# A change to a kernel

A Trainium2 kernel in Tile. Each change is traced through the code before it is run; then its result is given, and at the end why.

## The inputs

From the reference program:

~~~python
D_MODEL = 2048
BATCH = 1
SEQ = 256
DEPTH = 1
MIX_W = D_MODEL // 2
M_HEADS = 4
M_DH = MIX_W // M_HEADS
M_CONV = 4
M_CHUNK = 128
DA_HEADS = 8
DA_DH = MIX_W // (2 * DA_HEADS)
SB_HEADS = 8
SB_DH = MIX_W // SB_HEADS
Q_BLOCK = 128
N_BRANCH = 3
D_FF = ((8 * D_MODEL // 3 + 255) // 256) * 256
FF_CONV = 3
N_MOD = 6
EPS = 1e-6
IN_SIZES = (MIX_W, MIX_W, MIX_W, MIX_W, M_HEADS, M_HEADS,
            MIX_W, MIX_W, MIX_W,
            MIX_W, MIX_W, MIX_W,
            D_MODEL, D_MODEL, D_MODEL)
N_IN = sum(IN_SIZES)
kernel_name = "hybrid_mlstm_diffattn_stickbreak_convffn"
_drawn_inputs = setup_inputs
def setup_inputs(seed: int = 0) -> dict:
    key = jax.random.key(seed)
    ks = jax.random.split(key, 24)
    nrm = jax.random.normal
    L, D = DEPTH, D_MODEL
    return {
        "x": nrm(ks[0], (BATCH, SEQ, D), jnp.float32),
        "c": nrm(ks[1], (BATCH, D), jnp.float32),
        "w_ada": nrm(ks[2], (L, D, N_MOD * D), jnp.float32) * (0.5 * D ** -0.5),
        "b_ada": nrm(ks[3], (L, N_MOD * D), jnp.float32) * 0.02,
        "g_mix": 1.0 + 0.02 * nrm(ks[4], (L, D), jnp.float32),
        "g_ffn": 1.0 + 0.02 * nrm(ks[5], (L, D), jnp.float32),
        "w_in": nrm(ks[6], (L, D, N_IN), jnp.float32) * D ** -0.5,
        "b_gate_if": jnp.concatenate([0.1 * nrm(ks[7], (L, M_HEADS), jnp.float32),
                                      3.0 + 0.5 * nrm(ks[8], (L, M_HEADS), jnp.float32)], axis=-1),
        "w_mconv": nrm(ks[9], (L, M_CONV, 2 * MIX_W), jnp.float32) * M_CONV ** -0.5,
        "g_mout": 1.0 + 0.02 * nrm(ks[10], (L, M_HEADS, M_DH), jnp.float32),
        "g_dq": 1.0 + 0.02 * nrm(ks[11], (L, DA_DH), jnp.float32),
        "g_dk": 1.0 + 0.02 * nrm(ks[12], (L, DA_DH), jnp.float32),
        "lam_q1": 0.1 * nrm(ks[13], (L, DA_DH), jnp.float32),
        "lam_k1": 0.1 * nrm(ks[14], (L, DA_DH), jnp.float32),
        "lam_q2": 0.1 * nrm(ks[15], (L, DA_DH), jnp.float32),
        "lam_k2": 0.1 * nrm(ks[16], (L, DA_DH), jnp.float32),
        "g_dsub": 1.0 + 0.02 * nrm(ks[17], (L, 2 * DA_DH), jnp.float32),
        "w_branch": nrm(ks[18], (L, N_BRANCH, MIX_W, D), jnp.float32) * MIX_W ** -0.5,
        "w_out": nrm(ks[19], (L, D, D), jnp.float32) * D ** -0.5,
        "w_up": nrm(ks[20], (L, D, 2 * D_FF), jnp.float32) * D ** -0.5,
        "w_ffconv": nrm(ks[21], (L, FF_CONV, D_FF), jnp.float32) * FF_CONV ** -0.5,
        "w_down": nrm(ks[22], (L, D_FF, D), jnp.float32) * D_FF ** -0.5,
    }
def setup_inputs(seed=0):
    import zlib
    import numpy as np
    out = dict(_drawn_inputs(seed))
    spreads = {}
    factors = {'g_mix': 8.0,
     'g_ffn': 8.0,
     'g_mout': 8.0,
     'g_dq': 8.0,
     'g_dk': 8.0,
     'lam_q1': 8.0,
     'lam_k1': 8.0,
     'lam_q2': 8.0,
     'lam_k2': 8.0,
     'g_dsub': 8.0}
    for name, (base, spread) in spreads.items():
        noise = np.random.default_rng([zlib.crc32(name.encode()), seed]).standard_normal(out[name].shape)
        drawn = base * np.exp(spread * noise) if base else spread * noise
        out[name] = __import__('jax').numpy.asarray(drawn.astype(out[name].dtype))
    for name, factor in factors.items():
        out[name] = (out[name] * factor).astype(out[name].dtype)
    return out
~~~

## The kernel

This version passes the check below. Parts that the changes do not touch are left out, as marked.

~~~python
# ... lines 1 to 6 stand in the diff
from concourse.masks import make_identity
from concourse._compat import with_exitstack
F32 = mybir.dt.float32
F32R = mybir.dt.float32r
AF = mybir.ActivationFunctionType
ALU = mybir.AluOpType
AX = mybir.AxisListType
PSUM = bass.MemoryType.PSUM
P = 128
S = 256
NT = S // P
D = 2048
KD = D // P
MW = 1024
KM = MW // P
DFF = 5632
MH = 4
MDH = 256
HEADS = 8
EPS = 1e-6
LAM_INIT = 0.8 - 0.6 * math.exp(-0.3 * 0)
BIG = 3.0e38
C_MQ, C_MK, C_MV, C_MO = 0, 1024, 2048, 3072
C_IF = 4096
C_SQ, C_SK, C_SV = 7176, 8200, 9224
C_GM, C_GD, C_GS = 10248, 12296, 14344
# ... lines 33 to 39 left out
):
    nc = tc.nc
    x2d, out2d = x[0], out[0]
    w_ada, w_in, w_out, w_up, w_down = w_ada[0], w_in[0], w_out[0], w_up[0], w_down[0]
# ... lines 44 to 62 stand in the diff
    ident = const.tile([P, P], F32, name="ident")
# ... lines 64 to 69 stand in the diff
        nc.gpsimd.affine_select(out=m, in_=m, compare_op=cmp, fill=fill, base=0,
                                pattern=[[step, P]], channel_multiplier=chan)
        return m
    tri = masked("tri", 1.0, 0.0, 1, -1, ALU.is_gt)
    mstrict = masked("mstrict", 1.0, 0.0, -1, 1, ALU.is_gt)
    mcausal = masked("mcausal", 1.0, 0.0, -1, 1, ALU.is_ge)
    mdiff = masked("mdiff", BIG, -BIG, 1, -1, ALU.is_ge)
# ... lines 77 to 139 stand in the diff
            try:
                next(queue[0])
                done += 1
            except StopIteration:
                queue.popleft()
    def drain(queue):
        pump(queue, 1 << 30)
# ... lines 147 to 231 stand in the diff
    def split(hi, lo, src):
        A.copy(hi, src)
        V.tensor_tensor(lo, src, hi.bitcast(F32), ALU.subtract)
    hh = slots.tile([P, KD, S], F32R, tag="hh", name="hh")
    hl = slots.tile([P, KD, S], F32R, tag="hl", name="hl")
    hact = (lambda kt: hh[:, kt, :], lambda kt: hl[:, kt, :])
# ... lines 238 to 241 left out
        for tt in range(NT):
# ... lines 243 to 246 left out
    def norm_x(xt):
        ss = const.tile([P, NT], F32, name="ss1")
        sqd = slot(0, "sqd")
        for tt in range(NT):
            A.activation(sqd, xt[tt], AF.Square, accum_out=ss[:, tt:tt + 1])
        A.activation(ss, ss, AF.Sqrt, scale=1.0 / D, bias=eps_c)
        V.reciprocal(ss, ss)
        for tt in range(NT):
            A.activation(xt[tt], xt[tt], AF.Copy, scale=ss[:, tt:tt + 1])
        for k2 in range(KD // 2):
            pb = bank("pxt")
            for j in range(2):
                for tt in range(NT):
# ... lines 260 to 285 stand in the diff
        return lambda b: [(slice(0, 512), t[:, b * MW + ch * 512:b * MW + (ch + 1) * 512])]
    def dest_D(i):
        def f(b):
            pieces = []
            for lo_, hi_, t in ((0, 8, None), (8, 1032, dq), (1032, 2056, dk), (2056, 3080, dv)):
# ... lines 291 to 293 left out
                if t is None:
                    d = zif[:, b, s_:e_]
                else:
                    d = t[:, b * MW + s_ - lo_:b * MW + e_ - lo_]
# ... lines 298 to 305 stand in the diff
    for ch in range(2):
        first.append(("F", C_SK + ch * 512, 512, dest_F(skT, ch), 1.0))
    for ch in range(2):
# ... lines 309 to 359 stand in the diff
                A.activation(e4[:, j, :], e4[:, j, :], AF.Exp, scale=-1.0)
# ... lines 361 to 370 stand in the diff
                    V.tensor_tensor(sp[:, c0:c0 + P], sp[:, c0:c0 + P], mstrict, ALU.mult)
                yield
                pu = bank("pu")
                T.matmul(pu[:, 0:384], lhsT=tri, rhs=sp, start=True, stop=False)
# ... lines 375 to 379 left out
                yield
                po = bank("po")
                T.matmul(po[:, 0:S], lhsT=sv[:, h * P:(h + 1) * P], rhs=z[:, 0:S], start=True, stop=False)
                T.matmul(po[:, P:S], lhsT=sv[:, MW + h * P:MW + (h + 1) * P], rhs=z[:, 256:384], start=False, stop=True)
# ... lines 384 to 390 stand in the diff
            V.tensor_reduce(rs[:, i], sq.rearrange("p (t g d) -> p t g d", t=NT, d=64), AX.X, ALU.add)
            yield
        A.activation(rs, rs, AF.Sqrt, scale=1.0 / 64, bias=eps_c)
        V.reciprocal(rs, rs)
        yield
        qT, kT = slot(0, "qdT"), slot(1, "kdT")
        for i, (t, dst, g) in enumerate(((dq, qT, gdq_c), (dk, kT, gdk_c))):
# ... lines 398 to 403 left out
            for h2 in range(4):
                pb = bank("pdt")
                for j in range(2):
                    for tt in range(NT):
                        h = 2 * h2 + j
                        T.transpose(pb[:, j * S + tt * P:j * S + (tt + 1) * P],
# ... lines 410 to 416 stand in the diff
            sc, nm = [], tmp.tile([P, 2, 2], F32, tag="nm", name="nm")
            sm = tmp.tile([P, 2, 2], F32, tag="sm", name="sm")
            pcs = [bank("psc0"), bank("psc1")]
            for cc in range(2):
                cp = slice(cc * 64, cc * 64 + 64)
                T.matmul(pcs[cc][:, 0:P], lhsT=qT[cp, hs:hs + P], rhs=kT[cp, hs:hs + P], start=True, stop=True)
# ... lines 423 to 429 stand in the diff
                A.copy(t[:, P:S], pcs[cc][:, P:S])
                V.tensor_reduce(nm[:, cc, 0:1], t[:, 0:P], AX.X, ALU.max, negate=True)
                V.tensor_reduce(nm[:, cc, 1:2], t[:, P:384], AX.X, ALU.max, negate=True)
                sc.append(t)
# ... lines 434 to 441 left out
            for tt, cs in enumerate((slice(0, P), slice(P, 384))):
                V.tensor_scalar(a_[:, cs], a_[:, cs], sm[:, 0, tt:tt + 1], None, ALU.mult)
                V.scalar_tensor_tensor(a_[:, cs], sc[1][:, cs], sm[:, 1, tt:tt + 1], a_[:, cs], ALU.mult, ALU.add)
            yield
# ... lines 446 to 460 stand in the diff
        diff.out = (lambda kt: oh[:, kt, :], lambda kt: ol[:, kt, :])
        sq2 = slot(0, "dsq2")
        ro = const.tile([P, NT * HEADS], F32, name="ro")
        A.activation(sq2, od, AF.Square)
        V.tensor_reduce(ro, sq2.rearrange("p (g d) -> p g d", d=P), AX.X, ALU.add)
        yield
        A.activation(ro, ro, AF.Sqrt, scale=1.0 / P, bias=eps_c)
# ... lines 468 to 474 left out
    def to_features(tok, oh, ol, gcol):
        for h2 in range(KM // 2):
# ... lines 477 to 482 left out
            for j in range(2):
                h = 2 * h2 + j
                g = gcol(h)
                src = pb[:, j * S:(j + 1) * S]
# ... lines 487 to 489 left out
    def mlstm(mqT, mkT, sig):
# ... lines 491 to 505 left out
        A.activation(le, le, AF.Exp, scale=-1.0)
        A.activation(le, le, AF.Ln, bias=1.0)
# ... lines 508 to 523 left out
        a_c = const.tile([P, NT, MH], F32, name="a_c")
# ... lines 525 to 528 left out
        num = slot(0, "num")
        numv = num.rearrange("p (t h d) -> p t h d", t=NT, h=MH)
        den = const.tile([P, NT, MH], F32, name="den")
        ssq = const.tile([P, NT, MH], F32, name="ssq")
# ... lines 533 to 539 stand in the diff
            for c0 in (0, 256):
                V.tensor_tensor(ex[:, c0:c0 + P], ex[:, c0:c0 + P], mcausal, ALU.mult)
            yield
            psc = bank("psc")
# ... lines 544 to 568 left out
        A.activation(ssq, ssq, AF.Sqrt, scale=1.0 / MDH, bias=eps_c)
# ... lines 570 to 573 left out
        for tt in range(NT):
            for h in range(MH):
                V.scalar_tensor_tensor(numv[:, tt, h, :], numv[:, tt, h, :], ssq[:, tt, h:h + 1],
                                       sigv[:, tt, h, :], ALU.mult, ALU.mult)
            yield
        oh = slots.tile([P, KM, S], F32R, tag="s1", name="omh")
        ol = slots.tile([P, KM, S], F32R, tag="s2", name="oml")
# ... lines 581 to 639 stand in the diff
                for sft in (1, 2, 3):
                    V.scalar_tensor_tensor(yf[:, sft:S], src[:, 0:S - sft], wc(3 - sft), yf[:, sft:S],
                                           ALU.mult, ALU.add)
            for b in range(2):
                sg = wide("sg")
                yb = y[:, b * 512:(b + 1) * 512]
                A.activation(sg, yb, AF.Sigmoid)
                V.tensor_tensor(yb, yb, sg, ALU.mult)
# ... lines 648 to 677 stand in the diff
                k = 4 * ch + 2 * k2 + j
# ... lines 679 to 718 stand in the diff
                for sft in (1, 2):
                    V.scalar_tensor_tensor(yf[:, sft:S], src[:, 0:S - sft], wc(2 - sft), yf[:, sft:S],
                                           ALU.mult, ALU.add)
            for b in range(2):
                sg = wide("sg")
                A.activation(sg, y[b], AF.Sigmoid)
                V.tensor_tensor(y[b], y[b], sg, ALU.mult)
            tick()
# ... lines 727 to 733 stand in the diff
        drain(ada)
        act = (lambda kt: ath[kt // 8][:, kt % 8, :], lambda kt: atl[kt // 8][:, kt % 8, :])
        for n in range(4):
            acc = gemm("T", act, w_down, c0 * 512, n * 512, 512, 0, 4 * (c1 - c0))
# ... lines 738 to 744 stand in the diff
            tick()
_INS = ['x', 'c', 'w_ada', 'b_ada', 'g_mix', 'g_ffn', 'w_in', 'b_gate_if', 'w_mconv', 'g_mout', 'g_dq', 'g_dk',
        'lam_q1', 'lam_k1', 'lam_q2', 'lam_k2', 'g_dsub', 'w_branch', 'w_out', 'w_up', 'w_ffconv', 'w_down']
_OUTS = [((1, 256, 2048), 'float32')]
def kernel(**inputs):
# ... lines 750 to 756 left out
    for name in _INS:
        a = _np.ascontiguousarray(inputs[name])
        arrays[f"in_{name}_dram"] = a
        args.append(nc.dram_tensor(f"in_{name}_dram", a.shape, _mybir.dt.from_np(a.dtype), kind="ExternalInput").ap())
# ... lines 761 to 767 stand in the diff
    return got[0]
~~~

## The check

Each version is built for the chip and then run in the instruction-level simulator with its race detector on. The run must end, and the outputs must be finite and agree with the reference within bounds. A version can fail by a data race, a semaphore race, a deadlock, NaN or inf, wrong values, a read of memory that it has not written, or a refusal by the build. The simulator fills memory that was never written with NaN and refuses most reads of bytes that still belong to an earlier tile. Tile gives a tile its slot at its first write; tiles of one tag take their slots in the order in which the code first writes them, while other ready work may be reordered; a deadlock over slots is found when the kernel is built. The race detector takes semaphore waits and drains, with what follows from them, as order. Queue order serves between TensorE's matmuls and transposes, except in the row-tile case below; on another engine it does not order a compute instruction's write after an earlier compute instruction's read, whatever the distance. It also counts as data races, when nothing orders them, two engines on one PSUM bank and 32-partition quadrant, reads included; two matmuls from different row tiles of one tiling mode into one bank and quadrant; and two Pool instructions in which different Q7 cores both read or both write the same 16 partitions, the cores being counted from each operand's start partition. A wait on an engine's compute instruction covers its earlier compute instructions. Most reads of SBUF or PSUM bytes last written under another tensor's name are refused, padding included.

## Change 1, to the kernel above

~~~diff
--- before.py
+++ after.py
@@ -1,6 +1,6 @@
 import math
 from collections import deque
-from contextlib import ExitStack
+from contextlib import ExitStack, nullcontext
 import concourse.bass as bass
 import concourse.tile as tile
 from concourse import mybir
@@ -44,19 +44,23 @@
     w_branch = w_branch[0]
     const = ctx.enter_context(tc.tile_pool(name="const", bufs=1))
     slots = ctx.enter_context(tc.tile_pool(name="slots", bufs=1))
-    rawp = ctx.enter_context(tc.tile_pool(name="rawp", bufs=4))
-    hip = ctx.enter_context(tc.tile_pool(name="hip", bufs=2))
-    lop = ctx.enter_context(tc.tile_pool(name="lop", bufs=2))
-    accp = ctx.enter_context(tc.tile_pool(name="accp", bufs=2))
+    rawp = ctx.enter_context(tc.tile_pool(name="rawp", bufs=3))
+    adap = ctx.enter_context(tc.tile_pool(name="adap", bufs=3))
+    hip = ctx.enter_context(tc.tile_pool(name="hip", bufs=4))
+    lop = ctx.enter_context(tc.tile_pool(name="lop", bufs=4))
     tmp = ctx.enter_context(tc.tile_pool(name="tmp", bufs=2))
-    gp = ctx.enter_context(tc.tile_pool(name="gp", bufs=2, space=PSUM))
+    gp = ctx.enter_context(tc.tile_pool(name="gp", bufs=3, space=PSUM))
     mx = ctx.enter_context(tc.tile_pool(name="mx", bufs=4, space=PSUM))
-    def slot(i, name, n=2048):
+    adaps = ctx.enter_context(tc.tile_pool(name="adaps", bufs=1, space=PSUM))
+    def slot(i, name):
+        n = NT * MH * (MDH + 1) if i == 2 else 2048
         return slots.tile([P, n], F32, tag=f"s{i}", name=name)
     def bank(name):
         return mx.tile([P, 512], F32, tag="mx", name=name)
     def wide(name):
-        return tmp.tile([P, 512], F32, tag="wide", name=name, bufs=5)
+        return tmp.tile([P, 512], F32, tag="wide", name=name, bufs=3)
+    def sidewide(name):
+        return tmp.tile([P, 512], F32, tag="sidewide", name=name, bufs=4)
     def small(name):
         return tmp.tile([P, 256], F32, tag="small", name=name, bufs=3)
     V, A, T = nc.vector, nc.scalar, nc.tensor
@@ -64,6 +68,8 @@
     make_identity(nc, ident)
     ones = const.tile([P, P], F32, name="ones")
     nc.gpsimd.memset(ones, 1.0)
+    ones_r = const.tile([P, P], F32R, name="ones_r")
+    A.copy(ones_r, ones)
     def masked(name, base, fill, chan, step, cmp):
         m = const.tile([P, P], F32, name=name)
         nc.gpsimd.memset(m, base)
@@ -77,63 +83,70 @@
     eps_c = const.tile([P, 1], F32, name="eps_c")
     nc.gpsimd.memset(eps_c, EPS)
     rows = slot(2, "rows")
-    crow = rows[0:KD, 0:P]
+    crow, csig, rowsA = rows[0:KD, 0:P], rows[0:KD, P:2 * P], rows[0:80, 2 * P:3 * P]
     nc.sync.dma_start(crow, c[0].rearrange("(k p) -> k p", p=P))
-    rowsA = rows[0:43, 256:384]
+    A.activation(csig, crow, AF.Sigmoid)
+    b_rows = b_ada[0].rearrange("(k p) -> k p", p=P)
     nc.scalar.dma_start(rowsA[0:16], g_mix[0].rearrange("(k p) -> k p", p=P))
-    nc.scalar.dma_start(rowsA[16:32], g_ffn[0].rearrange("(k p) -> k p", p=P))
-    nc.scalar.dma_start(rowsA[32:40], g_mout[0].rearrange("h (k p) -> (h k) p", p=P))
-    nc.scalar.dma_start(rowsA[40:41], g_dsub)
-    for r in range(2):
-        nc.scalar.dma_start(rowsA[41:42, r * 64:(r + 1) * 64], g_dq)
-        nc.scalar.dma_start(rowsA[42:43, r * 64:(r + 1) * 64], g_dk)
-    rowsB = rows[0:64, 384:512]
-    nc.scalar.dma_start(rowsB, w_mconv[0].rearrange("j (k p) -> (j k) p", p=P))
-    NF = DFF // P
-    rowsC = rows[0:NF, 512:896].rearrange("k (j p) -> k j p", j=3)
-    nc.scalar.dma_start(rowsC, w_ffconv[0].rearrange("j (k p) -> k j p", p=P))
-    bif = const.tile([MH, 2], F32, name="bif")
-    nc.scalar.dma_start(bif, b_gate_if.rearrange("o (g h) -> h (o g)", h=MH))
-    lamv = rows[0:1, 896:1152].rearrange("o (v d) -> o v d", v=4)
-    for i, lv in enumerate((lam_q1, lam_k1, lam_q2, lam_k2)):
-        nc.scalar.dma_start(lamv[:, i, :], lv)
-    csig = rows[0:KD, P:2 * P]
-    A.activation(csig, crow, AF.Sigmoid)
+    nc.scalar.dma_start(rowsA[16:48], b_rows[0:32])
+    nc.scalar.dma_start(rowsA[48:80], b_rows[48:80])
     V.tensor_tensor(csig, csig, crow, ALU.mult)
     pc = bank("pc")
     T.transpose(pc[:, 0:KD], csig, ident[:KD, :KD])
-    ccol = const.tile([P, KD], F32, name="ccol")
-    V.tensor_copy(ccol, pc[:, 0:KD])
-    pv = bank("pv")
-    T.transpose(pv[:, 0:43], rowsA, ident[:43, :43])
-    T.transpose(pv[:, 43:107], rowsB, ident[:64, :64])
-    for j in range(3):
-        T.transpose(pv[:, 107 + 44 * j:151 + 44 * j], rowsC[:, j, :], ident[:NF, :NF])
-    cols = const.tile([P, 239], F32, name="cols")
-    A.copy(cols, pv[:, 0:239])
-    gmix_c, gffn_c = cols[:, 0:16], cols[:, 16:32]
-    gmout_c = cols[:, 32:40]
-    mconv_c = cols[:, 43:107]
-    ffconv_c = cols[:, 107:239]
-    gsub_c = const.tile([P, 1], F32, name="gsub_c")
-    V.tensor_scalar(gsub_c, cols[:, 40:41], 1.0 - LAM_INIT, None, ALU.mult)
-    gdq_c = const.tile([P, 1], F32, name="gdq_c")
-    V.tensor_scalar(gdq_c, cols[:, 41:42], 64.0 ** -0.5, None, ALU.mult)
-    gdk_c = cols[:, 42:43]
-    lp = rows[0:1, 1152:1280].rearrange("o (v d) -> o v d", v=2)
-    V.tensor_tensor(lp, lamv[:, 0::2, :], lamv[:, 1::2, :], ALU.mult)
-    ls = const.tile([1, 2], F32, name="ls")
-    V.tensor_reduce(ls, lp, AX.X, ALU.add)
-    A.activation(ls, ls, AF.Exp)
-    nl = const.tile([1, 1], F32, name="nl")
-    V.scalar_tensor_tensor(nl, ls[:, 1:2], -LAM_INIT, ls[:, 0:1], ALU.add, ALU.subtract)
-    plam = bank("plam")
-    T.matmul(plam[:, 0:1], lhsT=ones[0:1, :], rhs=nl, start=True, stop=True)
+    T.transpose(pc[:, KD:KD + 80], rowsA, ident[:80, :80])
+    colsA = const.tile([P, KD + 80], F32, name="colsA")
+    V.tensor_copy(colsA[:, 0:KD], pc[:, 0:KD])
+    V.tensor_copy(colsA[:, KD:KD + 80], pc[:, KD:KD + 80])
+    ccol, gmix_c = colsA[:, 0:16], colsA[:, 16:32]
+    bsh1_c, bsc1_c, bsh2_c, bsc2_c = (colsA[:, 32 + 16 * i:48 + 16 * i] for i in range(4))
+    for b_c in (bsc1_c, bsc2_c):
+        V.tensor_scalar(b_c, b_c, 1.0, None, ALU.add)
+    NF = DFF // P
+    cols = const.tile([P, 223], F32, name="cols")
+    gffn_c, gmout_c = cols[:, 0:16], cols[:, 16:24]
+    gsub_c, gdq_c, gdk_c = cols[:, 24:25], cols[:, 25:26], cols[:, 26:27]
+    mconv_c = cols[:, 27:91]
+    ffconv_c = cols[:, 91:223]
+    bif = const.tile([MH, 2], F32, name="bif")
     nlam = const.tile([P, 1], F32, name="nlam")
-    V.tensor_copy(nlam, plam[:, 0:1])
+    def late_vectors():
+        rows = slot(3, "rows2")
+        rowsB, rowsC = rows[0:27, 0:P], rows[0:64, P:2 * P]
+        rowsD = rows[0:NF, 2 * P:5 * P].rearrange("k (j p) -> k j p", j=3)
+        ld = nc.sync.dma_start
+        ld(rowsB[0:16], g_ffn[0].rearrange("(k p) -> k p", p=P))
+        ld(rowsB[16:24], g_mout[0].rearrange("h (k p) -> (h k) p", p=P))
+        ld(rowsB[24:25], g_dsub)
+        for r in range(2):
+            ld(rowsB[25:26, r * 64:(r + 1) * 64], g_dq)
+            ld(rowsB[26:27, r * 64:(r + 1) * 64], g_dk)
+        ld(rowsC, w_mconv[0].rearrange("j (k p) -> (j k) p", p=P))
+        ld(rowsD, w_ffconv[0].rearrange("j (k p) -> k j p", p=P))
+        ld(bif, b_gate_if.rearrange("o (g h) -> h (o g)", h=MH))
+        lamv = rows[0:1, 640:896].rearrange("o (v d) -> o v d", v=4)
+        for i, lv in enumerate((lam_q1, lam_k1, lam_q2, lam_k2)):
+            ld(lamv[:, i, :], lv)
+        pv = bank("pv")
+        T.transpose(pv[:, 0:27], rowsB, ident[:27, :27])
+        T.transpose(pv[:, 27:91], rowsC, ident[:64, :64])
+        for j in range(3):
+            T.transpose(pv[:, 91 + NF * j:91 + NF * (j + 1)], rowsD[:, j, :], ident[:NF, :NF])
+        A.copy(cols, pv[:, 0:223])
+        V.tensor_scalar(gsub_c, gsub_c, 1.0 - LAM_INIT, None, ALU.mult)
+        V.tensor_scalar(gdq_c, gdq_c, 64.0 ** -0.5, None, ALU.mult)
+        lp = rows[0:1, 896:1024].rearrange("o (v d) -> o v d", v=2)
+        V.tensor_tensor(lp, lamv[:, 0::2, :], lamv[:, 1::2, :], ALU.mult)
+        ls = const.tile([1, 2], F32, name="ls")
+        V.tensor_reduce(ls, lp, AX.X, ALU.add)
+        A.activation(ls, ls, AF.Exp)
+        nl = const.tile([1, 1], F32, name="nl")
+        V.scalar_tensor_tensor(nl, ls[:, 1:2], -LAM_INIT, ls[:, 0:1], ALU.add, ALU.subtract)
+        plam = bank("plam")
+        T.matmul(plam[:, 0:1], lhsT=ones[0:1, :], rhs=nl, start=True, stop=True)
+        V.tensor_copy(nlam, plam[:, 0:1])
     side = deque()
     ada = deque()
-    state = {"credit": 0.0, "side": 0.0}
+    state = {"ada": 0.0, "side": 0.0, "split": None, "load": None, "hold": None, "h": 0}
     def pump(queue, n):
         done = 0
         while queue and done < n:
@@ -147,85 +160,130 @@
     rates = {"ada": 0.0, "side": 1.0}
     def tick():
         for key, queue in (("ada", ada), ("side", side)):
-            state[key] = state.get(key, 0.0) + rates[key]
+            state[key] += rates[key]
             n = int(state[key])
             state[key] -= n
             pump(queue, n)
-    def ada_acc(col0):
-        acc = accp.tile([P, 512], F32, tag="acc", name=f"acc{col0}")
-        nc.gpsimd.memset(acc, 0.0)
-        nc.scalar.dma_start(acc[0:1, :], b_ada[0:1, col0:col0 + 512])
+    def ada_mac(accs, raw, kt0, nk):
+        for k in range(nk):
+            kt = kt0 + k
+            acc = accs[kt % len(accs)]
+            if kt < len(accs):
+                V.tensor_scalar(acc, raw[:, k, :], ccol[:, kt:kt + 1], None, ALU.mult)
+            else:
+                V.scalar_tensor_tensor(acc, raw[:, k, :], ccol[:, kt:kt + 1], acc, ALU.mult, ALU.add)
+    def partition_sums(acc):
+        pm = adaps.tile([P, 512], F32, tag="adaps", name="pm")
+        for k in range(4):
+            T.transpose(pm[:, k * P:(k + 1) * P], acc[:, k * P:(k + 1) * P], ident)
+        sums = tmp.tile([P, 4], F32, tag="sums", name="sums")
+        V.tensor_reduce(sums, pm.rearrange("p (k f) -> p k f", k=4), AX.X, ALU.add)
+        return sums
+    def ada_first(k0):
+        accs = [adap.tile([P, 512], F32, tag="acc", name="acc", bufs=2)]
+        if k0 == 0:
+            accs.append(sidewide("acc2"))
         for q in range(4):
             raw = rawp.tile([P, 4, 512], F32, tag="raw", name="raw")
-            nc.sync.dma_start(raw, w_ada[q * 512:(q + 1) * 512, col0:col0 + 512]
-                              .rearrange("(k p) f -> p k f", p=P))
-            for k in range(4):
-                kt = 4 * q + k
-                V.scalar_tensor_tensor(acc, raw[:, k, :], ccol[:, kt:kt + 1], acc, ALU.mult, ALU.add)
+            for i in range(2):
+                c0 = i * D + k0 * P
+                nc.sync.dma_start(raw[:, :, i * 256:(i + 1) * 256], w_ada[q * 512:(q + 1) * 512, c0:c0 + 256]
+                                  .rearrange("(k p) f -> p k f", p=P))
+            ada_mac(accs, raw, 4 * q, 4)
+            yield
+        if k0 == 0:
+            V.tensor_tensor(accs[0], accs[0], accs[1], ALU.add)
+        pm = partition_sums(accs[0])
+        ks = slice(k0, k0 + 2)
+        V.tensor_tensor(b1[:, ks], pm[:, 0:2], bsh1_c[:, ks], ALU.add)
+        V.tensor_tensor(a1[:, ks], pm[:, 2:4], bsc1_c[:, ks], ALU.add)
+        V.tensor_tensor(a1[:, ks], a1[:, ks], gmix_c[:, ks], ALU.mult)
+        make_h(k0, k0 + 2)
+    def ada_late(comp, g):
+        acc = adap.tile([P, 512], F32, tag="acc", name="acc", bufs=2)
+        c0 = comp * D + g * 512
+        for q in range(8):
+            raw = adap.tile([P, 2, 512], F32, tag="ada", name="araw")
+            with tc.issue_after(state["load"].ins):
+                nc.sync.dma_start(raw, w_ada[q * 256:(q + 1) * 256, c0:c0 + 512].rearrange("(k p) f -> p k f", p=P))
+            with tc.issue_after(state["split"].ins):
+                ada_mac([acc], raw, 2 * q, 2)
             yield acc
-    def ada_columns(comp, g):
-        for acc in ada_acc(comp * D + g * 512):
-            yield None
-        pm = bank("pm")
-        for k in range(4):
-            T.matmul(pm[:, k:k + 1], lhsT=acc[:, k * P:(k + 1) * P], rhs=ones[:, 0:1], start=True, stop=True)
-        yield pm
-    def ada_scale_shift(sh, sc, g, gcol, a_c, b_c):
-        for pm in ada_columns(sc, g):
-            yield
-        V.scalar_tensor_tensor(a_c[:, 4 * g:4 * g + 4], pm[:, 0:4], 1.0, gcol[:, 4 * g:4 * g + 4], ALU.add, ALU.mult)
-        for pm in ada_columns(sh, g):
-            yield
-        V.tensor_copy(b_c[:, 4 * g:4 * g + 4], pm[:, 0:4])
+    def ada_columns(comp, bcol, dst, gcol=None):
+        for g in range(4):
+            for acc in ada_late(comp, g):
+                yield
+            pm = partition_sums(acc)
+            ks = slice(4 * g, 4 * g + 4)
+            V.tensor_tensor(dst[:, ks], pm[:, 0:4], bcol[:, ks], ALU.add)
+            if gcol is not None:
+                V.tensor_tensor(dst[:, ks], dst[:, ks], gcol[:, ks], ALU.mult)
     def ada_row(comp, dst):
         for g in range(4):
-            for acc in ada_acc(comp * D + g * 512):
+            for acc in ada_late(comp, g):
                 yield
-            pr = bank("pr")
-            T.matmul(pr, lhsT=ones, rhs=acc, start=True, stop=True)
+            br = adap.tile([P, 2, 512], F32, tag="ada", name="br")[:, 0, :]
+            c0 = comp * D + g * 512
+            nc.gpsimd.dma_start(br[0:1, :], b_ada[0:1, c0:c0 + 512])
+            V.tensor_tensor(acc[0:1, :], acc[0:1, :], br[0:1, :], ALU.add)
+            pr = adaps.tile([P, 512], F32, tag="adaps", name="pr")
+            parts = adap.tile([P, 2, 512], F32R, tag="ada", name="parts")
+            split(parts[:, 0, :], parts[:, 1, :], acc)
+            for i in range(2):
+                T.matmul(pr, lhsT=ones_r, rhs=parts[:, i, :], start=i == 0, stop=i == 1)
             A.copy(dst[:, g * 512:(g + 1) * 512], pr)
     a1 = const.tile([P, KD], F32, name="a1")
     b1 = const.tile([P, KD], F32, name="b1")
     a2 = const.tile([P, KD], F32, name="a2")
     b2 = const.tile([P, KD], F32, name="b2")
-    def weights(rows, n):
-        raw = rawp.tile([P, 4, 512], F32, tag="raw", name="raw")
-        nc.sync.dma_start(raw[:, :, :n], rows.rearrange("(k p) f -> p k f", p=P))
-        hi = hip.tile([P, 4, 512], F32R, tag="hi", name="hi")
-        lo = lop.tile([P, 4, 512], F32R, tag="lo", name="lo")
-        A.copy(hi[:, :, :n], raw[:, :, :n])
-        V.tensor_tensor(lo[:, :, :n], raw[:, :, :n], hi[:, :, :n].bitcast(F32), ALU.subtract)
-        return hi, lo
-    def gemm(orient, act, W, row0, col0, n, kt0, kt1, last_evac=None, mov0=0):
-        acc = gp.tile([P, 2, 512], F32, tag="gp", name="gp")
+    def weights(rows, nk, n, hold=None):
+        if nk == 2:
+            raw = adap.tile([P, 2, 512], F32, tag="ada", name="raw2")
+        else:
+            raw = rawp.tile([P, 4, 512], F32, tag="raw", name="raw")
+        state["load"] = nc.sync.dma_start(raw[:, :nk, :n], rows.rearrange("(k p) f -> p k f", p=P))
+        his, los = [], []
+        for k0 in range(0, nk, 2):
+            hi = hip.tile([P, 2, 512], F32R, tag="hi", name="hi")
+            lo = lop.tile([P, 2, 512], F32R, tag="lo", name="lo")
+            A.copy(hi[:, :, :n], raw[:, k0:k0 + 2, :n])
+            with tc.issue_after(hold.ins) if hold else nullcontext():
+                state["split"] = V.tensor_tensor(lo[:, :, :n], raw[:, k0:k0 + 2, :n], hi[:, :, :n].bitcast(F32),
+                                                 ALU.subtract)
+            his.append(hi)
+            los.append(lo)
+        return his, los
+    def gemm(orient, act, W, row0, col0, n, kt0, kt1, hold=None):
+        acc = [gp.tile([P, 512], F32, tag="gp", name="gp") for _ in range(2)]
         ah, al = act
+        started, left = set(), {}
+        nt = 2 if orient == "T" else n // P
+        per = 1 if orient == "T" else 2
+        def mms(t, ks, s0, wh, wl):
+            if orient == "T":
+                o, sl = acc[t][:, :n], slice(t * P, (t + 1) * P)
+            else:
+                o, sl = acc[t // 2][:, (t % 2) * S:(t % 2 + 1) * S], slice(t * P, (t + 1) * P)
+            for w, acts in ((wh, (ah, al)), (wl, (ah,))):
+                for k in ks:
+                    wk = w[k // 2][:, k % 2, :]
+                    for a in acts:
+                        b = t // per
+                        start = b not in started
+                        started.add(b)
+                        kw = dict(start=start, stop=s0 + k == kt1 - 1 and w is wl, skip_group_check=True)
+                        if orient == "T":
+                            T.matmul(o, lhsT=a(s0 + k)[:, sl], rhs=wk[:, :n], **kw)
+                        else:
+                            T.matmul(o, lhsT=wk[:, sl], rhs=a(s0 + k), **kw)
         for s0 in range(kt0, kt1, 4):
+            nk = min(4, kt1 - s0)
             r0 = row0 + s0 * P
-            wh, wl = weights(W[r0:r0 + 512, col0:col0 + n], n)
-            first, last = s0 == kt0, s0 + 4 >= kt1
-            if orient == "T":
-                for tt in range(NT):
-                    o = acc[:, tt, :n]
-                    ts = slice(tt * P, (tt + 1) * P)
-                    for k in range(4):
-                        kt = s0 + k
-                        T.matmul(o, lhsT=ah(kt)[:, ts], rhs=wh[:, k, :n], start=first and k == 0, stop=False)
-                        T.matmul(o, lhsT=al(kt)[:, ts], rhs=wh[:, k, :n], start=False, stop=False)
-                    for k in range(4):
-                        T.matmul(o, lhsT=ah(s0 + k)[:, ts], rhs=wl[:, k, :n], start=False,
-                                 stop=last and k == 3)
-            else:
-                for f in range(n // P):
-                    o = acc[:, f // 2, (f % 2) * S:(f % 2 + 1) * S]
-                    fs = slice(f * P, (f + 1) * P)
-                    for k in range(4):
-                        kt = s0 + k
-                        T.matmul(o, lhsT=wh[:, k, fs], rhs=ah(kt), start=first and k == 0 and f % 2 == 0,
-                                 stop=False, skip_group_check=True)
-                        T.matmul(o, lhsT=wh[:, k, fs], rhs=al(kt), start=False, stop=False, skip_group_check=True)
-                    for k in range(4):
-                        T.matmul(o, lhsT=wl[:, k, fs], rhs=ah(s0 + k), start=False,
-                                 stop=last and k == 3, skip_group_check=True)
+            wh, wl = weights(W[r0:r0 + nk * P, col0:col0 + n], nk, n, hold if s0 > kt0 else None)
+            last = s0 + nk >= kt1
+            for ks in ([range(nk)] if last else [range(k0, k0 + 2) for k0 in range(0, nk, 2)]):
+                for t in range(nt):
+                    mms(t, ks, s0, wh, wl)
             if not last:
                 tick()
         return acc
@@ -260,26 +318,21 @@
                     k = 2 * k2 + j
                     T.transpose(pb[:, j * S + tt * P:j * S + (tt + 1) * P], xt[tt][:, k * P:(k + 1) * P], ident)
             A.copy(xnT[k2 // 4][:, (k2 % 4) * 512:(k2 % 4 + 1) * 512], pb)
-    def make_h(g):
-        for k in range(4):
-            kt = 4 * g + k
+    def make_h(kt0, kt1):
+        for kt in range(kt0, kt1):
             t = small("ht")
             V.tensor_scalar(t, xnT_k(kt), a1[:, kt:kt + 1], b1[:, kt:kt + 1], ALU.mult, ALU.add)
             split(hh[:, kt, :], hl[:, kt, :], t)
-    ada_groups = [ada_scale_shift(0, 1, g, gmix_c, a1, b1) for g in range(4)]
-    next(ada_groups[0])
+        state["h"] = kt1
     xt = load_x()
-    for _ in range(3):
-        next(ada_groups[0])
+    h0 = ada_first(0)
+    next(h0)
     norm_x(xt)
-    for _ in ada_groups[0]:
+    for _ in h0:
         pass
-    make_h(0)
-    sqT, skT, sv = slot(0, "sqT"), slot(1, "skT"), slot(2, "sv")
+    sqT, skT, sv = slot(0, "sqT"), slot(1, "skT"), slot(2, "sv")[:, 0:2048]
     dq, dk, dv = slot(5, "dq"), slot(6, "dk"), slot(7, "dv")
     zif = const.tile([P, NT, 8], F32, name="zif")
-    mv = slots.tile([P, NT, MH, MDH + 1], F32, tag="s10", name="mv")
-    nc.gpsimd.memset(mv[:, :, :, MDH:MDH + 1], 1.0)
     def dest_F(t, ch):
         return lambda b: [(slice(0, 512), t[:, ch * 1024 + b * 512:ch * 1024 + (b + 1) * 512])]
     def dest_T(t, ch):
@@ -298,8 +351,7 @@
                 pieces.append((slice(s_ - i * 440, e_ - i * 440), d))
             return pieces
         return f
-    def dest_V(ch):
-        return lambda b: [(slice(0, 512), mv[:, b, 2 * ch:2 * ch + 2, 0:MDH])]
+    NE = 12
     first = []
     for ch in range(2):
         first.append(("F", C_SQ + ch * 512, 512, dest_F(sqT, ch), 128.0 ** -0.5))
@@ -309,51 +361,56 @@
         first.append(("T", C_SV + ch * 512, 512, dest_T(sv, ch), 1.0))
     for i in range(7):
         first.append(("T", C_IF + 440 * i, 440, dest_D(i), 1.0))
-    for ch in range(2):
-        first.append(("T", C_MV + ch * 512, 512, dest_V(ch), 1.0))
     def shaped(src, dst):
         return src.rearrange("p (a b) -> p a b", a=dst.shape[1]) if len(dst.shape) == 3 else src
-    def partial(ci, kt0, kt1):
+    def partial(ci, kt0, kt1, on_pool=True):
         orient, col0, n, dest, scale = first[ci]
+        while state["h"] < kt1:
+            pump(ada, 1)
         acc = gemm(orient, hact, w_in, 0, col0, n, kt0, kt1)
         for b in range(2):
+            if kt0 and on_pool:
+                t = wide("part")
+                A.activation(t[:, :n], acc[b][:, :n], AF.Copy, scale=scale)
             for cs, d in dest(b):
-                src = shaped(acc[:, b, cs], d)
                 if kt0 == 0:
-                    A.activation(d, src, AF.Copy, scale=scale)
+                    A.activation(d, shaped(acc[b][:, cs], d), AF.Copy, scale=scale)
+                elif on_pool:
+                    nc.gpsimd.tensor_tensor(d, d, shaped(t[:, cs], d), ALU.add)
                 else:
-                    V.scalar_tensor_tensor(d, src, scale, d, ALU.mult, ALU.add)
+                    V.scalar_tensor_tensor(d, shaped(acc[b][:, cs], d), scale, d, ALU.mult, ALU.add)
         tick()
+    ada.extend(ada_first(k0) for k0 in range(2, KD, 2))
+    rates["ada"] = 0.4
+    for ci in range(10):
+        partial(ci, 0, 2)
+    for ci in range(10):
+        partial(ci, 2, 4)
+    with tc.issue_after(state["load"].ins):
+        late_vectors()
     rates["ada"] = 0.8
-    ada.append(ada_groups[1])
-    for ci in range(10):
+    for ci in range(10, 13):
         partial(ci, 0, 4)
+    for ci in range(13):
+        partial(ci, 4, 8)
+    for ci in range(NE):
+        partial(ci, 8, 12)
     drain(ada)
-    make_h(1)
-    ada.extend([ada_groups[2], ada_groups[3]])
-    for ci in range(10):
-        partial(ci, 4, 8)
-    for ci in range(10, 15):
-        partial(ci, 0, 8)
-    drain(ada)
-    make_h(2)
-    make_h(3)
-    rates["ada"] = 0.0
     def stick():
         oh = slots.tile([P, KM, S], F32R, tag="s3", name="osh")
         ol = slots.tile([P, KM, S], F32R, tag="s4", name="osl")
         stick.out = (lambda kt: oh[:, kt, :], lambda kt: ol[:, kt, :])
-        e8, z8 = slot(8, "e8"), slot(9, "z8")
-        for b0 in range(0, HEADS, 4):
+        ez = slot(9, "ez")
+        for b0 in range(0, HEADS, 2):
             zs = []
-            e4 = e8[:, 0:1536].rearrange("p (j t) -> p j t", j=4)
-            for j in range(4):
+            e4 = ez[:, 0:768].rearrange("p (j t) -> p j t", j=2)
+            for j in range(2):
                 h = b0 + j
                 pz = bank("pz")
                 hs = h * S
                 T.matmul(pz[:, 0:256], lhsT=skT[:, hs:hs + P], rhs=sqT[:, hs:hs + S], start=True, stop=True)
                 T.matmul(pz[:, 256:384], lhsT=skT[:, hs + P:hs + S], rhs=sqT[:, hs + P:hs + S], start=True, stop=True)
-                z = z8[:, j * 384:(j + 1) * 384]
+                z = ez[:, 768 + j * 384:768 + (j + 1) * 384]
                 V.tensor_copy(z, pz[:, 0:384])
                 zs.append(z)
                 A.activation(e4[:, j, :], z, AF.Abs)
@@ -361,10 +418,10 @@
                 yield
             A.activation(e4, e4, AF.Ln, bias=1.0)
             yield
-            for j in range(4):
+            for j in range(2):
                 h = b0 + j
                 z = zs[j]
-                sp = wide("sp")[:, 0:384]
+                sp = sidewide("sp")[:, 0:384]
                 V.scalar_tensor_tensor(sp, z, 0.0, e4[:, j, :], ALU.max, ALU.add)
                 V.scalar_tensor_tensor(z, z, 0.0, e4[:, j, :], ALU.min, ALU.subtract)
                 for c0 in (0, 256):
@@ -384,7 +441,7 @@
                 split(oh[:, h, :], ol[:, h, :], po[:, 0:S])
                 yield
     def diff():
-        sq = slot(2, "dsq")
+        sq = slot(2, "dsq")[:, 0:2048]
         rs = const.tile([P, 2, NT, 16], F32, name="rs")
         for i, t in enumerate((dq, dk)):
             A.activation(sq, t, AF.Square)
@@ -410,7 +467,7 @@
                                     t[:, tt * MW + h * P:tt * MW + (h + 1) * P], ident)
                 A.activation(dst[:, h2 * 512:(h2 + 1) * 512], pb, AF.Copy, scale=g)
                 yield
-        od = slot(2, "od")
+        od = slot(2, "od")[:, 0:2048]
         odv = od.rearrange("p (t h d) -> p t h d", t=NT, h=HEADS)
         for h in range(HEADS):
             hs = h * S
@@ -423,7 +480,7 @@
                 T.matmul(pcs[cc][:, P:384], lhsT=qT[cp, hs + P:hs + S], rhs=kT[cp, hs:hs + S], start=True, stop=True)
             md = mdiff.unsqueeze(1).broadcast_to([P, 2, P])
             for cc in range(2):
-                t = wide("dsc")[:, 0:384]
+                t = sidewide("dsc")[:, 0:384]
                 tv3 = t.rearrange("p (b s) -> p b s", s=P)
                 pv3 = pcs[cc][:, 0:384].rearrange("p (b s) -> p b s", s=P)
                 V.tensor_tensor(tv3[:, 0::2, :], pv3[:, 0::2, :], md, ALU.min)
@@ -446,15 +503,14 @@
             pa = bank("pa")
             for b in range(3):
                 T.transpose(pa[:, b * P:(b + 1) * P], a_[:, b * P:(b + 1) * P], ident)
-            aT = wide("aT")[:, 0:384]
+            aT = sidewide("aT")[:, 0:384]
             A.copy(aT, pa[:, 0:384])
             yield
-            po = bank("pod")
             v_ = lambda st: dv[:, st * MW + h * P:st * MW + (h + 1) * P]
-            T.matmul(po[:, 0:P], lhsT=aT[:, 0:P], rhs=v_(0), start=True, stop=True)
-            T.matmul(po[:, P:S], lhsT=aT[:, P:256], rhs=v_(0), start=True, stop=False)
-            T.matmul(po[:, P:S], lhsT=aT[:, 256:384], rhs=v_(1), start=False, stop=True)
-            A.copy(odv[:, :, h, :], po[:, 0:S].rearrange("p (t d) -> p t d", t=NT))
+            T.matmul(pa[:, 0:P], lhsT=aT[:, 0:P], rhs=v_(0), start=True, stop=True)
+            T.matmul(pa[:, P:S], lhsT=aT[:, P:256], rhs=v_(0), start=True, stop=False)
+            T.matmul(pa[:, P:S], lhsT=aT[:, 256:384], rhs=v_(1), start=False, stop=True)
+            A.copy(odv[:, :, h, :], pa[:, 0:S].rearrange("p (t d) -> p t d", t=NT))
             yield
         oh = slots.tile([P, KM, S], F32R, tag="s6", name="odh")
         ol = slots.tile([P, KM, S], F32R, tag="s7", name="odl")
@@ -533,7 +589,7 @@
         for h in range(MH):
             pm_ = bank("pmb")
             T.matmul(pm_[:, 0:S], lhsT=sel[:, h, :], rhs=M, start=True, stop=True)
-            ex = wide("ex")[:, 0:384]
+            ex = sidewide("ex")[:, 0:384]
             V.tensor_scalar(ex[:, 0:S], pm_[:, 0:S], a_c[:, 0, h:h + 1], 0.0, ALU.subtract, ALU.max)
             V.tensor_scalar(ex[:, S:384], pm_[:, P:S], a_c[:, 1, h:h + 1], 0.0, ALU.subtract, ALU.max)
             A.activation(ex, ex, AF.Exp, scale=-1.0)
@@ -581,59 +637,76 @@
         mlstm.out = (lambda kt: oh[:, kt, :], lambda kt: ol[:, kt, :])
         yield from to_features(num, oh, ol, lambda h: gmout_c[:, h:h + 1])
     mg = []
+    def mg_of(ch, b):
+        return mg[ch // 2][:, (ch % 2) * 1024 + b * 512:(ch % 2) * 1024 + (b + 1) * 512]
+    def gates(col_g, ch, dst):
+        acc = gemm("F", hact, w_in, 0, col_g + ch * 512, 512, 0, KD)
+        for b in range(2):
+            A.activation(dst(ch, b), acc[b], AF.Sigmoid)
+        tick()
     def branch(bi, col_g, act, order):
         for ch in range(4):
-            acc = gemm("F", hact, w_in, 0, col_g + ch * 512, 512, 0, KD)
-            sg = [wide("sg"), wide("sg")]
-            for b in range(2):
-                A.activation(sg[b], acc[:, b, :], AF.Sigmoid)
-            tick()
+            if order == 0:
+                sg = [mg_of(ch, 0), mg_of(ch, 1)]
+            else:
+                sg = [wide("sg"), wide("sg")]
+                gates(col_g, ch, lambda c_, b: sg[b])
             accb = gemm("F", act, w_branch[bi], 0, ch * 512, 512, 0, KM)
             for b in range(2):
-                d = mg[ch // 2][:, (ch % 2) * 1024 + b * 512:(ch % 2) * 1024 + (b + 1) * 512]
-                sgb = sg[b]
-                if order == 0:
-                    V.tensor_tensor(d, accb[:, b, :], sgb, ALU.mult)
-                else:
-                    V.tensor_tensor(sgb, accb[:, b, :], sgb, ALU.mult)
-                    V.tensor_tensor(d, d, sgb, ALU.add)
+                d = mg_of(ch, b)
+                V.tensor_tensor(sg[b], accb[b], sg[b], ALU.mult)
+                if order:
+                    V.tensor_tensor(d, d, sg[b], ALU.add)
                 if order == 2:
                     h0 = (ch % 2) * 4 + 2 * b
                     split(mgh[ch // 2][:, h0:h0 + 2, :], mgl[ch // 2][:, h0:h0 + 2, :],
                           d.rearrange("p (a t) -> p a t", a=2))
             tick()
-    rates["ada"] = 0.36
-    gt1 = [None]
-    gt2 = [None]
+    rates["ada"] = 0.0
     def ada_rest():
-        for g in range(4):
-            yield from ada_scale_shift(3, 4, g, gffn_c, a2, b2)
-        gt1[0] = slot(10, "gt1", NT * MH * (MDH + 1))
-        yield from ada_row(2, gt1[0])
-    for ci in range(15):
-        partial(ci, 8, 16)
+        yield from ada_columns(3, bsh2_c, b2)
+        yield from ada_columns(4, bsc2_c, a2, gffn_c)
+    ada.append(ada_rest())
+    rates["side"] = 2.4
+    for ci in range(13):
+        partial(ci, 12 if ci < NE else 8, 16, on_pool=False)
         if ci == 5:
             side.append(stick())
+    rates["side"] = 2.0
+    rates["ada"] = 0.9
+    mg.append(slot(8, "mg0"))
+    for ch in range(2):
+        gates(C_GS, ch, mg_of)
     drain(side)
-    mg += [slot(8, "mg0"), slot(9, "mg1")]
-    rates["side"] = 3.0
-    ada.append(ada_rest())
+    mg.append(slot(9, "mg1"))
     side.append(diff())
+    rates["side"] = 3.4
+    for ch in range(2, 4):
+        gates(C_GS, ch, mg_of)
     branch(2, C_GS, stick.out, 0)
     drain(side)
     sig = slot(5, "sig")
+    rates["ada"] = 1.2
     for ch in range(2):
         acc = gemm("T", hact, w_in, 0, C_MO + ch * 512, 512, 0, KD)
         for tt in range(NT):
-            A.activation(sig[:, tt * MW + ch * 512:tt * MW + (ch + 1) * 512], acc[:, tt, :], AF.Sigmoid)
+            A.activation(sig[:, tt * MW + ch * 512:tt * MW + (ch + 1) * 512], acc[tt], AF.Sigmoid)
+        tick()
+    mv = slots.tile([P, NT, MH, MDH + 1], F32, tag="s2", name="mv")
+    nc.gpsimd.memset(mv[:, :, :, MDH:MDH + 1], 1.0)
+    for ch in range(2):
+        acc = gemm("T", hact, w_in, 0, C_MV + ch * 512, 512, 0, KD)
+        for tt in range(NT):
+            A.copy(mv[:, tt, 2 * ch:2 * ch + 2, 0:MDH], acc[tt].rearrange("p (h d) -> p h d", h=2))
         tick()
     mqT, mkT = slot(3, "mqT"), slot(4, "mkT")
+    rates["ada"] = 0.2
     for t, col0, f0 in ((mqT, C_MQ, 0), (mkT, C_MK, 8)):
         for ch in range(2):
             acc = gemm("F", hact, w_in, 0, col0 + ch * 512, 512, 0, KD)
             y = t[:, ch * 1024:(ch + 1) * 1024]
             for f in range(4):
-                src = acc[:, f // 2, (f % 2) * S:(f % 2 + 1) * S]
+                src = acc[f // 2][:, (f % 2) * S:(f % 2 + 1) * S]
                 yf = y[:, f * S:(f + 1) * S]
                 wc = lambda j: mconv_c[:, j * 16 + f0 + ch * 4 + f:j * 16 + f0 + ch * 4 + f + 1]
                 A.activation(yf, src, AF.Copy, scale=wc(3))
@@ -648,30 +721,47 @@
             tick()
     side.append(mlstm(mqT, mkT, sig))
     rates["side"] = 2.0
+    rates["ada"] = 0.9
     branch(1, C_GD, diff.out, 1)
     drain(side)
     mgh = [slots.tile([P, 8, S], F32R, tag=f"s{i}", name=f"mgh{i}") for i in (3, 4)]
     mgl = [slots.tile([P, 8, S], F32R, tag=f"s{i}", name=f"mgl{i}") for i in (5, 6)]
-    x2 = [slot(0, "x2a"), slot(7, "x2b")]
-    for tt in range(NT):
-        nc.scalar.dma_start(x2[tt], x2d[tt * P:(tt + 1) * P, :])
+    gt1 = slot(0, "gt1")
+    ada.append(ada_row(2, gt1))
+    rates["ada"] = 1.4
     branch(0, C_GM, mlstm.out, 2)
     drain(ada)
+    x2 = [slot(1, "x2a")[:, 0:D], slot(2, "x2b")[:, 0:D]]
+    for tt in range(NT):
+        nc.gpsimd.dma_start(x2[tt], x2d[tt * P:(tt + 1) * P, :])
     mact = (lambda kt: mgh[kt // 8][:, kt % 8, :], lambda kt: mgl[kt // 8][:, kt % 8, :])
     xT = [slot(8, "xTa"), slot(9, "xTb")]
     ss2 = const.tile([P, NT, 4], F32, name="ss2")
+    r2 = const.tile([P, NT], F32, name="r2")
     for ch in range(4):
         acc = gemm("T", mact, w_out, 0, ch * 512, 512, 0, KD)
         cs = slice(ch * 512, (ch + 1) * 512)
         for tt in range(NT):
             t = wide("t512")
-            V.tensor_tensor(t, acc[:, tt, :], gt1[0][:, cs], ALU.mult)
+            V.tensor_tensor(t, acc[tt], gt1[:, cs], ALU.mult)
             V.tensor_tensor(x2[tt][:, cs], x2[tt][:, cs], t, ALU.add)
             A.activation(t, x2[tt][:, cs], AF.Square, accum_out=ss2[:, tt, ch:ch + 1])
+            if ch == 2 and tt == 1:
+                A.activation(r2[:, 0:1], ss2[:, 1, 2:3], AF.Sqrt)
+            if ch == 3:
+                r = r2[:, tt:tt + 1]
+                V.tensor_reduce(r, ss2[:, tt, :], AX.X, ALU.add)
+                A.activation(r, r, AF.Sqrt, scale=1.0 / D, bias=eps_c)
+                V.reciprocal(r, r)
+                dg = small("dg")[:, 0:P]
+                state["hold"] = V.tensor_scalar(dg, ident, r, None, ALU.mult)
+                if tt == 0:
+                    prb = bank("prb")
+                T.matmul(prb[:, tt * P:(tt + 1) * P], lhsT=ones, rhs=dg, start=True, stop=True)
         for k2 in range(2):
             pb = bank("px2")
-            for j in range(2):
-                for tt in range(NT):
+            for tt in range(NT):
+                for j in range(2):
                     k = 4 * ch + 2 * k2 + j
                     T.transpose(pb[:, j * S + tt * P:j * S + (tt + 1) * P], x2[tt][:, k * P:(k + 1) * P], ident)
             for j in range(2):
@@ -679,40 +769,33 @@
                 A.activation(xT[k // 8][:, (k % 8) * S:(k % 8 + 1) * S], pb[:, j * S:(j + 1) * S], AF.Copy,
                              scale=a2[:, k:k + 1])
         tick()
-    r2 = const.tile([P, NT], F32, name="r2")
-    V.tensor_reduce(r2, ss2, AX.X, ALU.add)
-    A.activation(r2, r2, AF.Sqrt, scale=1.0 / D, bias=eps_c)
-    V.reciprocal(r2, r2)
-    prb = bank("prb")
-    for tt in range(NT):
-        dg = small("dg")[:, 0:P]
-        V.tensor_scalar(dg, ident, r2[:, tt:tt + 1], None, ALU.mult)
-        T.matmul(prb[:, tt * P:(tt + 1) * P], lhsT=ones, rhs=dg, start=True, stop=True)
-    rbc = small("rbc")
-    A.copy(rbc, prb[:, 0:S])
     hh2 = slots.tile([P, KD, S], F32R, tag="hh", name="hh2")
     hl2 = slots.tile([P, KD, S], F32R, tag="hl", name="hl2")
     h2act = (lambda kt: hh2[:, kt, :], lambda kt: hl2[:, kt, :])
-    for k4 in range(4):
-        u = xT[k4 // 2][:, (k4 % 2) * 1024:(k4 % 2 + 1) * 1024].rearrange("p (k t) -> p k t", k=4)
-        V.tensor_tensor(u, u, rbc.unsqueeze(1).broadcast_to([P, 4, S]), ALU.mult)
-        for j in range(4):
-            k = 4 * k4 + j
-            A.activation(hh2[:, k, :], u[:, j, :], AF.Identity, bias=b2[:, k:k + 1])
-            V.scalar_tensor_tensor(hl2[:, k, :], u[:, j, :], b2[:, k:k + 1], hh2[:, k, :].bitcast(F32),
-                                   ALU.add, ALU.subtract)
-    gt2[0] = slot(8, "gt2")
-    ada.append(ada_row(5, gt2[0]))
-    rates["ada"] = 0.4
+    lows = []
+    for k in range(0, KD, 2):
+        u = xT[k // 8][:, (k % 8) * S:(k % 8 + 2) * S].rearrange("p (k t) -> p k t", k=2)
+        with tc.issue_after(lows[-3].ins if len(lows) > 2 else state["hold"].ins):
+            V.tensor_tensor(u, u, prb[:, 0:S].unsqueeze(1).broadcast_to([P, 2, S]), ALU.mult)
+        for j in range(2):
+            b = b2[:, k + j:k + j + 1]
+            A.activation(hh2[:, k + j, :], u[:, j, :], AF.Identity, bias=b)
+            lows.append(V.scalar_tensor_tensor(hl2[:, k + j, :], u[:, j, :], b, hh2[:, k + j, :].bitcast(F32),
+                                               ALU.add, ALU.subtract))
+    state["hold"] = lows[5]
+    gt2 = slot(8, "gt2")
+    rates["ada"] = 0.8
     NCH = DFF // 512
     for half, (c0, c1) in enumerate(((0, 6), (6, NCH))):
-        ath = [slots.tile([P, 8, S], F32R, tag=f"s{i}", name=f"ath{i}") for i in (1, 2, 3)]
-        atl = [slots.tile([P, 8, S], F32R, tag=f"s{i}", name=f"atl{i}") for i in (4, 5, 6)]
+        ath = [slots.tile([P, 8, S], F32R, tag=f"s{i}", name=f"ath{i}") for i in (0, 3, 4)]
+        atl = [slots.tile([P, 8, S], F32R, tag=f"s{i}", name=f"atl{i}") for i in (5, 6, 7)]
         for ch in range(c0, c1):
-            accg = gemm("F", h2act, w_up, 0, ch * 512, 512, 0, KD)
+            if ch == 1:
+                ada.append(ada_row(5, gt2))
+            accg = gemm("F", h2act, w_up, 0, ch * 512, 512, 0, KD, hold=state["hold"] if ch == 0 else None)
             y = [wide("y"), wide("y")]
             for f in range(4):
-                src = accg[:, f // 2, (f % 2) * S:(f % 2 + 1) * S]
+                src = accg[f // 2][:, (f % 2) * S:(f % 2 + 1) * S]
                 yf = y[f // 2][:, (f % 2) * S:(f % 2 + 1) * S]
                 wc = lambda j: ffconv_c[:, j * 44 + ch * 4 + f:j * 44 + ch * 4 + f + 1]
                 A.activation(yf, src, AF.Copy, scale=wc(2))
@@ -727,7 +810,7 @@
             accu = gemm("F", h2act, w_up, 0, DFF + ch * 512, 512, 0, KD)
             i, j0 = (ch - c0) // 2, ((ch - c0) % 2) * 4
             for b in range(2):
-                V.tensor_tensor(y[b], accu[:, b, :], y[b], ALU.mult)
+                V.tensor_tensor(y[b], accu[b], y[b], ALU.mult)
                 ks = slice(j0 + 2 * b, j0 + 2 * b + 2)
                 split(ath[i][:, ks, :], atl[i][:, ks, :], y[b].rearrange("p (a t) -> p a t", a=2))
             tick()
@@ -738,7 +821,7 @@
             cs = slice(n * 512, (n + 1) * 512)
             for tt in range(NT):
                 t = wide("t512")
-                V.tensor_tensor(t, acc[:, tt, :], gt2[0][:, cs], ALU.mult)
+                V.tensor_tensor(t, acc[tt], gt2[:, cs], ALU.mult)
                 V.tensor_tensor(x2[tt][:, cs], x2[tt][:, cs], t, ALU.add)
                 if half == 1:
                     nc.scalar.dma_start(out2d[tt * P:(tt + 1) * P, cs], x2[tt][:, cs])
@@ -761,7 +844,7 @@
     for i, (shape, dtype) in enumerate(_OUTS):
         dt = _mybir.dt.from_np(_np.dtype(dtype))
         args.append(nc.dram_tensor(f"out_{i}_dram", shape, dt, kind="ExternalOutput").ap())
-    with _tile.TileContext(nc) as tc:
+    with _tile.TileContext(nc, schedule_with_timeline_sim=True) as tc:
         kernel_body(tc, *args)
     r = _run(nc, [arrays], core_ids=[0])
     got = tuple(r.results[0][f"out_{i}_dram"] for i in range(len(_OUTS)))
~~~

### Trace

1. Hunks in order.
- Import of `nullcontext`; pools: `rawp` 4 to 3, new `adap` 3, `hip`/`lop` 4, `accp` gone, `gp` 3 one-bank tiles, new `adaps` 1 bank. `slot(2)` grows to 2056 columns; `wide` 5 to 3, `sidewide` 4.
- `ones_r`; `rows` split between slot 2 (early) and slot 3 (`late_vectors`).
- `ada_*` rewritten with `partition_sums`, `ada_first`, `ada_late`; `weights` in pairs; `gemm` with two bank tiles and a `started` set.
- `make_h(kt0, kt1)`, `partial` with Pool adds; s10 gone, `mv` on s2.
- `stick` by pairs on slot 9; `diff` reuses `pa`; gates written into `mg`.
- New slots for `gt1`, `x2`, `ath`, `atl`; norm 2 moved into the w_out loop; `issue_after` edges; a scheduler flag.

2. PSUM space: `gp` 3, `mx` 4, `adaps` 1, each tile 512 fp32 = one 2 KiB bank. That makes 8, exactly what the partition has.

3. SBUF, bytes per partition. Before: slots 10·8192+8224+32768 = 122912, raw 32768, hi/lo 32768, acc 4096, wide 10240, small 3072: 205856. After: slots 9·8192+8224+32768 = 114720, raw 24576, hi/lo 32768, `adap` 12288+4096, wide 6144, sidewide 8192, small 3072: 205856 again. Beside these, `ones_r` adds 512, `colsA` 384, `sums` 64; the shorter `cols` and the dropped `ccol`, `gsub_c`, `gdq_c` give back near 190. Growth is about 770 bytes. Some mLSTM constants are in left-out lines, so the total cannot be formed; a residual risk remains.

4. Early vectors. `rowsA` is 80 rows: 0:16 g_mix, 16:48 from `b_rows[0:32]` (components 0, 1), 48:80 from `b_rows[48:80]` (3, 4). Every row of 128 columns is written before the transpose. `pc[:, 16:96]` is 80 columns; `colsA` slices are 16:32 gmix, then 32, 48, 64, 80 for shift1, scale1, shift2, scale2. The scale ones get +1, matching the old `(x + 1) * g`.

5. Late vectors. `rowsB` 27 rows: 16 + 8 + 1 + 1 + 1, with both 64-column halves of rows 25 and 26 loaded. Columns 27 + 64 + 3·44 = 223, the width of `cols`. Could a reader precede them? The call stands before `gffn_c`, `mconv_c`, `gdq_c`, `bif` and `nlam` are read by any traced instruction. Slot 3 is next taken by `osh`, after these reads. Where `xt` and `xnT` live is in left-out lines; printed lines neither put `xnT` on slot 3 nor exclude it.

6. `ada_first(0)`: raw q=0 holds 256 shift columns and 256 scale columns. kt 0 and 1 initialise `accs[0]` and `accs[1]`, kt 2..15 add; then both are summed. For k0 = 2 a single acc, kt 0 initialises. `partition_sums` transposes four blocks, so `pm[p, k, f]` is acc[f, kP+p]; reducing f gives the column sum. Indices 0:2 are shift, 2:4 scale. Right.

7. Could `while state["h"] < kt1: pump(ada, 1)` spin on an empty queue? `h0` leaves h = 2; seven generators bring 4, 6, ..., 16. kt1 is at most 12 before `drain(ada)`, 16 afterwards. It ends.

8. `partial`: ci 0..9 take 0-2, 2-4; ci 10..12 take 0-4; all 13 take 4-8; ci 0..11 take 8-12 then 12-16; ci 12 takes 8-16. Each k-tile is covered once. kt0 = 0 writes d, later trips add. Pool reads `d` and `t`, both SBUF: the Trainium skill's bar on GpSimd touching PSUM is respected because ScalarE first copies `acc[b]` into `t`. All operands start at partition 0, so each Q7 core keeps its own 16 partitions.

9. `gemm` flags. F, n=512: t=0 starts bank 0, t=1 goes to columns 256:512 with start False. The Trainium skill says a starting matmul clears the bits of the whole bank, so t=1's first write overwrites and later ones accumulate. t=2 starts bank 1. The second pair of k finds b in `started`. In the T form each t has its own bank. Every product hi·hi, lo-act·hi, hi·lo-weight occurs once per k. With nk = 2 one hi tile is made; with 4, `w[k // 2][:, k % 2]` selects properly.

10. Rotation. `hi`/`lo` with 4 slots hold two groups; every earlier group's matmuls are traced before the next write. `gp` needs 2 of 3, evacuated before the next gemm. `wide`: y, y, sg occupies 3; the second sg waits on the first sg's multiply, which is traced earlier. Branch order 1 holds two `sg`, side generators shown use `sidewide`. `ada` tag: `br` and `parts` take at most 2 of 3. Unseen lines of mlstm may use `wide`; one slot still turns over there.

11. `issue_after` edges: `state["load"]`, `state["split"]`, `hold` and `lows[-3]` all name instructions already traced, on the engine of the followers, so no edge points forwards. In the up gemm at ch 0 the queue `ada` is empty until ch 1.

12. `ada_row`: only `br[0:1]` is written and only that row is read. `acc[0:1]` gets the bias, then `split`, then two F32R matmuls with `ones_r`, start on the first, stop on the second. `pr` and `pm` share one bank with Tile's waits.

13. `diff` reuse of `pa`: transposes, `A.copy(aT, ...)`, then matmul into the same bank. The write after read is tracked on one tile. Column P:S starts once, then accumulates; the earlier 0:P group is already complete when its bits are cleared.

14. Slot lifetimes: s9 `ez` ends at `drain(side)`, then `mg1`; s2 `sv`, `dsq`, `od`, `mv`, `oml`, `x2b` follow in order, each read out first. s0 `num` is done before `gt1`; `gt1` is done before `ath`. s8 `xTa` is consumed before `gt2`. x2 on s1, s2 stays until the output while `ath`/`atl` use 0, 3-7. `mv` has its ones column set and the other 256 copied.

15. Norm 2: at ch 2 a Sqrt of a written sum lands in `r2[:, 0:1]`, later overwritten by the reduce. At ch 3 all four `ss2` columns exist. `prb` keeps its bank through two `px2` tiles of four. `V.tensor_tensor(u, u, prb...)` has one PSUM input, as allowed.

16. No fault follows from the printed lines. Riskiest accesses are the slot 3 reuse and the staged `hh` production; `while state["h"] < kt1` closes the latter. The remaining doubt is space and the unseen slot numbers. The forecast is that the version should pass.

Verdict before the run: it passes the check (chance of passing: 77 in 100).

### Result

The version passed the check.

## Why change 1 passed

A near version read memory that it had not written, or went out of bounds:

~~~text
RuntimeError: Attempt to read data for sbuf tensor hh_132 (id: 23) accessed memory that's uninitialized
~~~

From that version to this one:

~~~diff
--- before.py
+++ after.py
@@ -147,5 +147,5 @@
     side = deque()
     ada = deque()
-    state = {"ada": 0.0, "side": 0.0, "split": None, "load": None, "hold": None}
+    state = {"ada": 0.0, "side": 0.0, "split": None, "load": None, "hold": None, "h": 0}
     def pump(queue, n):
         done = 0
@@ -324,4 +324,5 @@
             V.tensor_scalar(t, xnT_k(kt), a1[:, kt:kt + 1], b1[:, kt:kt + 1], ALU.mult, ALU.add)
             split(hh[:, kt, :], hl[:, kt, :], t)
+        state["h"] = kt1
     xt = load_x()
     h0 = ada_first(0)
@@ -365,4 +366,6 @@
     def partial(ci, kt0, kt1, on_pool=True):
         orient, col0, n, dest, scale = first[ci]
+        while state["h"] < kt1:
+            pump(ada, 1)
         acc = gemm(orient, hact, w_in, 0, col0, n, kt0, kt1)
         for b in range(2):
~~~

The riskiest place is the early start: `partial(ci, 0, 2)` and `partial(ci, 2, 4)` run while `ada_first` is still producing `hh` two k-tiles at a time. `make_h` runs only after a generator's fourth `yield`, at its fifth `next`.

`h0` leaves k-tiles 0 and 1 written. Each `partial(ci, 0, 2)` is one group, so its `gemm` never ticks; only the closing `tick()` does. Ten ticks at `rates["ada"] = 0.4` give at most four resumes of `ada_first(2)`, so `make_h(2, 4)` has not run when `partial(0, 2, 4)` would read k-tile 2.

The line that closes this is `while state["h"] < kt1: pump(ada, 1)`, with `state["h"] = kt1` in `make_h`. One pump finishes `ada_first(2)` and starts the next generator.

The near version lacked both lines. Its message, a read of `hh_132` as "uninitialized", fits a matmul traced before the split that writes that part; the likely first read is k-tile 2 in `partial(0, 2, 4)`, as the message names no index. The rule comes from the code's trace order and the check's refusal of never-written memory: a write traced later cannot be a dependency of an earlier read.

The trace in hindsight. Step 7 together with step 16 decided it: step 16 names "the staged `hh` production" and the guard that closes it, and step 7 shows the guard ends. Neither counts the pace of the pump, at most four resumes against the five needed, which shows that the guard is necessary.

The space sums in step 3 recount to 205856 on both sides.

Steps 3, 5 and 10 rested partly on left-out lines: the mLSTM constants, the home of `xt` and `xnT`, and possible uses of `wide`. The pass settles that the tiles fit and that the slots neither deadlock nor collide in this build and simulation; a run on a chip is not run.

To carry over. When a producer is a generator advanced by fractional ticks, count its resumes up to the step that writes the data, against the first traced consumer. Look for a line that forces the producer forward before that read.
